# A change to a kernel

A Trainium2 kernel in raw Bass. Each change is traced through the code before it is run; then its result is given, and at the end why.

## The inputs

From the reference program:

~~~python
D_MODEL = 1024
BATCH = 1
SEQ = 256
DEPTH = 2
D_MIX = D_MODEL
SSD_WIDTH = D_MIX // 2
SSD_HEAD_DIM = 64
SSD_HEADS = SSD_WIDTH // SSD_HEAD_DIM
SSD_GROUPS = 2
SSD_STATE = 64
SSD_CONV = 4
SSD_CONV_DIM = SSD_WIDTH + 2 * SSD_GROUPS * SSD_STATE
SSD_CHUNK = 128
DT_MIN = 0.001
DT_MAX = 0.1
HGRN_WIDTH = D_MIX // 4
HGRN_HEAD_DIM = 64
HGRN_HEADS = HGRN_WIDTH // HGRN_HEAD_DIM
HGRN_CHUNK = 16
GATE_FLOOR = 1e-30
RET_WIDTH = D_MIX // 4
RET_HEAD_DIM = 64
RET_HEADS = RET_WIDTH // RET_HEAD_DIM
RET_CHUNK = 128
ROPE_BASE = 10000.0
IN_WIDTHS = (SSD_WIDTH, SSD_CONV_DIM, SSD_HEADS,
             HGRN_WIDTH, HGRN_WIDTH, HGRN_WIDTH, HGRN_WIDTH,
             RET_WIDTH, RET_WIDTH, RET_WIDTH, RET_WIDTH)
D_IN = SSD_WIDTH + SSD_CONV_DIM + SSD_HEADS + 4 * HGRN_WIDTH + 4 * RET_WIDTH
N_GROUPS = 4
EXPERTS_PER_GROUP = 8
N_EXPERTS = N_GROUPS * EXPERTS_PER_GROUP
TOP_K = 2
D_EXPERT = D_MODEL // 4
ADA_SCALE = 0.5
EPS = 1e-6
N_MIXERS = 2
N_A = (DEPTH + 1) // 2
def setup_inputs(seed=0):
    out = dict(first_inputs(seed))
    for name, value in second_inputs(seed + 1).items():
        if name != "x":
            out[name + "_2"] = value
    return out
def setup_inputs(seed=0):
    import zlib
    import numpy as np
    out = dict(_drawn_inputs(seed))
    spreads = {}
    factors = {'norm_ffn_g': 2.729,
     'conv_b': 3.522,
     'ssd_norm_g': 4.012,
     'hgrn_lower_bounds': 6.0,
     'hgrn_norm_g': 6.261,
     'b_grp': 5.473,
     'b_exp': 3.978,
     'ffn_conv_b_2': 6.947,
     'rg_conv_b_2': 4.184,
     'rg_ba_2': 51.11,
     'rg_bx_2': 21.554,
     'gla_b_alpha_2': 8.0}
    for name, (base, spread) in spreads.items():
        noise = np.random.default_rng([zlib.crc32(name.encode()), seed]).standard_normal(out[name].shape)
        drawn = base * np.exp(spread * noise) if base else spread * noise
        out[name] = jnp.asarray(drawn.astype(out[name].dtype))
    for name, factor in factors.items():
        out[name] = (out[name] * factor).astype(out[name].dtype)
    return out
~~~

## The kernel

This version passes the check below. Parts that the changes do not touch are left out, as marked.

~~~python
from contextlib import ExitStack, nullcontext
import numpy as np
import concourse.bass as bass
from concourse import mybir
F32 = mybir.dt.float32
U32 = mybir.dt.uint32
ALU = mybir.AluOpType
ACT = mybir.ActivationFunctionType
AX = mybir.AxisListType
P = 128
D = 1024
T = 256
# ... lines 13 to 15 left out
SSD_HEADS, SSD_GROUPS, SSD_CONV = 8, 2, 4
# ... lines 17 to 34 left out
EXPERT_SLOTS, EXPERT_STEP = 48, 64
# ... lines 36 to 41 left out
COLS = {
# ... lines 43 to 46 left out
    "dt_bias": DEPTH, "a_log": DEPTH, "hgrn_norm_g": 2 * DEPTH,
# ... lines 48 to 51 left out
    "ident": P, "ones": P, "mean_256": P, "mean_head": P, "causal": TRI, "level_mask": len(LEVELS) * P,
# ... lines 53 to 66 left out
IN_WIDTHS = {"hf": 256, "hq": 256, "bc": 256, "dt": SSD_HEADS, "rq": 256, "xs0": 256, "rk": 256, "xs1": 256, "tok": 512,
# ... lines 68 to 89 left out
    def tick(self, *events):
        self.n += 1
        return self.mark(*events)
# ... lines 93 to 99 left out
    def then_inc(self, sem, n):
        return self
    def wait_ge(self, sem, n):
        return self
# ... lines 104 to 116 left out
def weight_order():
# ... lines 118 to 120 left out
    for l in range(DEPTH):
# ... lines 122 to 130 left out
        for key in main:
# ... lines 132 to 134 left out
            elif key in [("gate_up", l, p, 1) for p in MOE_ADA]:
# ... lines 136 to 148 left out
    def __init__(self, tensor, size, at=0):
        self.tensor, self.size, self.at = tensor, size, at
# ... lines 151 to 160 left out
class MixerSpace:
    def __init__(self, a, beside):
# ... lines 163 to 171 left out
        self.score, self.dec, self.gmat = take(2, TRI), take(2, TRI), take(2, TRI)
# ... lines 173 to 199 left out
        a.at = mark
# ... lines 201 to 244 left out
                       self.both[:, n % 2, :].rearrange("p (n t) -> p n t", **seg)]
    def both_t(self, n):
        return self.both[:, n % 2, :].rearrange("p (n t) -> p n t", t=T)
def two_stacks_kernel(nc, weights, table, x_in, out):
    with ExitStack() as ctx:
        def sb(name, cols):
            return ctx.enter_context(nc.sbuf_tensor(name, [P, cols], F32))
        def sem(name):
            return ctx.enter_context(nc.semaphore(name))
        RING_UNITS, ADA_UNITS = 8, 2
        ARENA = 16928
        ring = sb("weight_ring", (RING_UNITS + ADA_UNITS) * UNIT)
        tab = sb("parameter_table", N_COLS)
        x = sb("residual", KT * T)[:, :].rearrange("p (k t) -> p k t", t=T)
        h = sb("normed", KT * T)[:, :].rearrange("p (k t) -> p k t", t=T)
        arena = sb("arena", ARENA)
        mods = sb("modulations", 4 * 48)
        small = sb("gains", 8 + 8 + 16)
        rstd = sb("rstd", T)[:, :]
        rstd_final = sb("rstd_final", T)[:, :]
        final = sb("final_weights", 16)
# ... lines 266 to 271 stand in the diff
        s_table, s_later, s_x, s_out = sem("s_table"), sem("s_table_later"), sem("s_x"), sem("s_out")
        s_ring = [sem(f"s_ring{i}") for i in range(RING_UNITS)]
        s_ada_ring = [sem(f"s_ada_ring{i}") for i in range(ADA_UNITS)]
        PE = Signal(sem("s_tensor"), places)
        V = Signal(sem("s_vector"), places)
        S = Signal(sem("s_scalar"), places)
        G = Signal(sem("s_gpsimd"), places)
        ADA = Signal(sem("s_ada_vector"), places)
        GATE_UP = Signal(sem("s_gate_up"), places)
        DOWN = Signal(sem("s_down"), places)
        SIGNALS = (PE, V, S, G, ADA, GATE_UP, DOWN)
        counting = [True]
        def at(*event):
            if counting[0]:
                return places.get(event, (s_out, 1))
            return places[event]
        order = weight_order()
        sizes = chunk_sizes()
        assert sorted(map(str, order)) == sorted(map(str, sizes))
        where, reuse, landing, number = [], [], [], {key: k for k, key in enumerate(order)}
# ... lines 292 to 319 left out
        def col(name, i=0, n=1, parts=P):
            o = OFFSET[name] + i
            return tab[0:parts, o:o + n]
        mix = MixerSpace(Arena(arena, ARENA), squares_flat)
# ... lines 324 to 330 left out
        ident, ones = col("ident", 0, P), col("ones", 0, P)
        mean_all, mean_256, mean_head = col("mean_all", 0, P), col("mean_256", 0, P), col("mean_head", 0, P)
        dt_u, dt_e, dt, cum = [mix.dts[:, n, :] for n in range(4)]
# ... lines 334 to 356 left out
        def mix_bank(u):
            return banks[{"z0": 2, "z1": 0}.get(u, ROT["mix"][UNITS.index(u) % 2])]
        def tensor_program(pe):
            def feature_bank(w, m0, ncols, rhs, nk, bank, *events, norm=None):
                tiles = -(-ncols // P)
                ms, ks = range(m0, min(m0 + 2, tiles)), range(nk)
                for m, k in [(m, k) for m in ms for k in ks] if norm is None else [(m, k) for k in ks for m in ms]:
                    width = min(P, ncols - m * P)
# ... lines 365 to 369 left out
                    ins = pe.matmul(bank[0:width, (m - m0) * T:(m - m0 + 1) * T], w[:, k, m * P:m * P + width], rhs[:, k, :],
                                    start=start, stop=(k == nk - 1), skip_group_check=norm is not None)
# ... lines 372 to 389 left out
            def keep_going(bank, count, width=T):
                for _ in range(count):
                    pe.matmul(bank[:, 0:width], mean_all, tab[:, 0:width], start=True, stop=True)
# ... lines 393 to 395 left out
            def weighted_values(bank, rows, cols, v, g384, *events):
                pe.matmul(bank[rows, cols:cols + T], v[0], g384[:, 0:T], start=True, stop=False)
                pe.matmul(bank[rows, cols + P:cols + T], v[1], g384[:, T:TRI], start=False,
                          stop=True).then_inc(*PE.tick(*events))
            def level_products(lv, n, pair):
# ... lines 401 to 407 left out
                for i in range(count):
                    for g, members, blocks in groups:
                        b, m = blocks[i // len(members)], members[i % len(members)]
                        tile, row, rows = lv.heads[m]
                        ins = pe.matmul(banks[pair(n)[g]][:, i * P:(i + 1) * P], lhs[row:row + rows, tile, b * P:b * P + P],
                                        rhs[row:row + rows, tile, t0[b]:t0[b] + P], start=True, stop=True)
                        if i == count - 1:
                            ins.then_inc(*PE.tick(("level", lv.tag, n, g)))
            def in_halves(l):
                first = piece(("in", l, UNITS[0]), KT)
                pe.wait_ge(*landed("in", l, UNITS[0]))
                feature_bank(first, 0, 2 * P, h, KT, mix_bank(UNITS[0]), ("in", l, UNITS[0]), ("used", "in", l, UNITS[0]),
                             norm=NORM_OF["mix", l])
                yield
                for n, u in enumerate(UNITS):
                    if n == 0:
                        continue
                    tokens = u in ("tok0", "tok1")
                    key = ("in", l, "tok" if tokens else u)
                    w = piece(key, KT)
                    bank = mix_bank(u)
                    pe.wait_ge(*landed(*key))
                    if u == "z0":
                        pe.wait_ge(*at("decayed", l, RET_HEADS - 1))
                    elif n >= 2:
                        pe.wait_ge(*at("in_free", l, "hg" if u == "z1" else UNITS[n - 2]))
# ... lines 434 to 440 stand in the diff
                            else:
                                ins = pe.matmul(bank[0:width, part * T:(part + 1) * T], w[:, k, part * P:part * P + width],
                                                h[:, k, :], start=(k == 0), stop=(k == KT - 1))
                        if part == parts - 1:
                            ins.then_inc(*PE.tick(("in", l, u), *[("used", *key)] * (u != "tok0")))
                        yield
            def mixer(l):
                settle_stage(("mix", l))
                halves = in_halves(l)
                lv = hg_levels[l]
                def project(n=1):
                    for _ in range(n):
                        next(halves)
                def level(n):
                    if n < 0:
                        pe.wait_ge(*at("in_free", l, "hq"))
                        pe.wait_ge(*at("hk", l))
# ... lines 458 to 463 stand in the diff
                    pe.wait_ge(*at("cum", l))
                    for n, (src, b) in enumerate(((cum, 0), (cum, 1), (dt, 0), (dt, 1))):
                        ins = pe.matmul(banks[3][:, n * 8:(n + 1) * 8], src[0:8, b * P:(b + 1) * P], ident[0:8, 0:8],
                                        start=True, stop=True)
                    ins.then_inc(*PE.tick(("turned", l)))
                def ssd_scores():
                    pe.wait_ge(*at("conv", l, 4))
                    for grp in range(2):
                        pe.wait_ge(*at("level_placed", lv.tag, 7, grp))
                        r = slice(64 * grp, 64 * grp + 64)
                        bank = banks[4 + grp]
                        pe.matmul(bank[:, 0:T], mix.conv[r, 4, 0:P], mix.conv[r, 5, :], start=True, stop=True)
                        pe.matmul(bank[:, T:TRI], mix.conv[r, 4, P:T], mix.conv[r, 5, P:T], start=True,
                                  stop=True).then_inc(*PE.tick(("ssd_score", l, grp)))
                def turn_xs():
                    pe.wait_ge(*at("conv", l, 2))
                    for b in range(2):
                        pe.wait_ge(*at("score", l, b))
                        for m in range(4):
                            ins = pe.transpose(banks[4 + b][:, m * P:(m + 1) * P], mix.conv[:, m, b * P:(b + 1) * P], ident)
                        ins.then_inc(*PE.tick(("xs_turned", l, b)))
                def spread_cum(n):
                    pe.wait_ge(*at("cols8", l)) if n == 0 else pe.wait_ge(*at("spread_read", l, n - 1))
                    pe.matmul(banks[3][:, 0:T], ident[0:8, n:n + 1].broadcast_to([8, P]), cum[0:8, :], start=True,
                              stop=True).then_inc(*PE.tick(("spread", l, n)))
                def ssd_values(n):
                    if n == 0:
                        pe.wait_ge(*at("xs_tok", l, 1))
                    pe.wait_ge(*at("gmat", l, n))
                    rows = slice(64 * (n % 2), 64 * (n % 2) + 64)
                    weighted_values(banks[4 + n // 4], rows, (n // 2 % 2) * T,
                                    [mix.xs_tok[:, b, n * HEAD:(n + 1) * HEAD] for b in range(2)],
                                    mix.gmat[:, n % 2, :], ("ssd", l, n))
                def retention_scores(n):
# ... lines 498 to 504 left out
                    for j in range(2):
                        pe.matmul(bank[:, 0:T], mix.rk[r, j, 0:P], mix.rq[r, j, :], start=(j == 0), stop=(j == 1),
                                  tile_position=(32 * n, 0))
                    for j in range(2):
                        ins = pe.matmul(bank[:, T:TRI], mix.rk[r, j, P:T], mix.rq[r, j, P:T], start=(j == 0),
                                        stop=(j == 1), tile_position=(32 * n, 0))
# ... lines 511 to 514 left out
                                        [mix.v_tok[:, b, v_at + n * HEAD:v_at + (n + 1) * HEAD] for b in range(2)],
                                        scores[:, n, :], (event, l, n))
                def hgrn_values():
                    pe.wait_ge(*at("in_free", l, "tok1"))
                    for g in range(2):
                        pe.wait_ge(*at("level_placed", lv.tag, 7, g))
                    head_values(0, mix.scores, "hg_out")
                def retention_values():
                    pe.wait_ge(*at("head_copy", l, 0))
                    pe.wait_ge(*at("decayed", l, 3))
                    head_values(256, mix.rs, "ret_out")
                def head_mean(n):
                    if n == 0:
                        pe.wait_ge(*at("spread_read", l, SSD_HEADS - 1))
                    pe.wait_ge(*at("head_sq", l, n))
                    pe.matmul(banks[3 + 4 * n][:, :], mean_head, (mix.hk, mix.rk)[n].rearrange("p a t -> p (a t)"),
                              start=True, stop=True).then_inc(*PE.tick(("head_ms", l, n)))
                project(4)
                level(-1)
                project()
# ... lines 535 to 540 stand in the diff
                turned()
                level(3)
                project()
                level(4)
                project()
                level(5)
                project()
                level(6)
                project()
                level(7)
                project()
                ssd_scores()
                project()
                spread_cum(0)
                project()
                spread_cum(1)
                project()
                turn_xs()
                spread_cum(2)
                retention_scores(0)
# ... lines 561 to 592 left out
                def out_bank(g, ks):
                    w = piece(("out", l, g // 2), KT)
                    for j in range(2):
                        m = 4 * (g // 2) + 2 * (g % 2) + j
                        for k in ks:
                            src = mix.o[:, k, :] if k < 4 else mix.mixed[:, k - 4, :]
                            ins = pe.matmul(mix_out(m), w[:, k, m % 4 * P:(m % 4 + 1) * P], src,
                                            start=(j == 0 and k == 4), stop=(k == 3), skip_group_check=True)
# ... lines 601 to 621 left out
            def gathered_experts(l):
# ... lines 623 to 641 left out
                def turn_weights(g):
                    pe.wait_ge(*at("w_pick", l, g))
                    for q in range(PAIRS):
                        ins = pe.transpose(misc[:, q * P:(q + 1) * P], mo.w_pick[:, q * P:(q + 1) * P], ident)
                    ins.then_inc(*PE.tick(("w_turned", l, g)))
                def turn_pick(i):
                    for n in range(2):
                        for b in range(2):
                            ins = pe.transpose(misc[:, n * T + b * P:n * T + (b + 1) * P],
                                               mo.pick[:, b, (2 * i + n) * P:(2 * i + n + 1) * P], ident)
                    ins.then_inc(*PE.tick(("pick_turned", l, i)))
                def beside(p):
# ... lines 654 to 665 left out
                    elif p % PAIRS == 1:
# ... lines 667 to 676 left out
                    elif p % PAIRS == 2:
# ... lines 678 to 688 left out
                    elif g + 1 < N_GROUPS:
# ... lines 690 to 695 left out
                def gate_up(p, c):
# ... lines 697 to 705 left out
                    for kk in range(2):
                        k = 2 * c + kk
                        for j in range(2):
                            rows = (2 * q + j) * EXPERT_SLOTS
                            ins = pe.matmul(bank[64 * j:64 * j + 64, :], mo.gath[:, half, k, rows:rows + EXPERT_STEP],
                                            wv[:, 2 * kk + j, :], start=(k == 0), stop=(k == KT - 1))
                    ins.then_inc(*GATE_UP.tick(("used", *key), *[("gate_up", l, p)] * (c == 3)))
                def turn_hid(p):
# ... lines 714 to 716 left out
                    for f in range(2):
                        ins = pe.transpose(banks[6][:, f * P:(f + 1) * P], mo.hid[:, f * P:(f + 1) * P], ident)
# ... lines 719 to 743 left out
                def scatter(i, groups):
                    for j in range(2):
                        m = 2 * i + j
                        for n in groups:
                            ins = pe.matmul(moe_out(m), mo.y_group[n][:, m * P:(m + 1) * P],
                                            mo.pick_t[:, n, :], start=(n == 0 and j == 0), stop=(n == N_GROUPS - 1),
                                            skip_group_check=True)
# ... lines 751 to 790 left out
            def dense_experts(l):
                pe.wait_ge(*at("h_tok", l))
                for b in range(2):
                    pe.wait_ge(*at("combined", l))
                    ins = pe.transpose(banks[1][0:32, b * P:(b + 1) * P], mo.cmb[:, b, :], ident)
                ins.then_inc(*PE.tick(("comb_turned", l)))
                pe.wait_ge(*at("comb_t", l))
                for e in range(0, N_EXPERTS, 2):
# ... lines 799 to 801 left out
                    for j in range(2):
                        ins = pe.matmul(banks[i][:, j * T:(j + 1) * T], ident[0:32, e + j:e + j + 1].broadcast_to([32, P]),
# ... lines 804 to 806 left out
                for e in range(N_EXPERTS + 1):
                    if e < N_EXPERTS:
# ... lines 809 to 813 left out
                        for base, bank in ((0, banks[0]), (FE, banks[1])):
# ... lines 815 to 825 left out
                            elif e % 2 == 0:
# ... lines 827 to 829 left out
                    if e > 0:
# ... lines 831 to 835 left out
                        for f in range(2):
                            for m in range(KT):
                                ins = pe.matmul(moe_out(m), wv[:, f, m * P:(m + 1) * P], mo.d_hid[:, j % 2, f, :],
                                                start=(j == 0 and f == 0 and m % 2 == 0),
                                                stop=(j == N_EXPERTS - 1 and f == 1), skip_group_check=True)
                        ins.then_inc(*DOWN.tick(("d_down", l, j), ("used", *key)))
            def moe(l):
# ... lines 843 to 851 left out
                for b in range(2):
                    for c in range(2):
                        for k in range(4):
                            ins = pe.transpose(banks[2 + 2 * b + c][:, k * P:(k + 1) * P],
                                               h[:, 4 * c + k, b * P:(b + 1) * P], ident)
# ... lines 857 to 899 left out
            def project_out(stage, name, src, norm, ready):
                for c in range(2):
                    key = (name, 0, c)
                    pe.wait_ge(*landed(*key))
                    for half in range(2):
# ... lines 905 to 907 left out
                        else:
                            w = piece(key, KT)
                            for k in range(KT):
                                pe.wait_ge(*at(ready, k // 2))
                                for m in range(2):
                                    ins = pe.matmul(banks[0][:, m * T:(m + 1) * T], w[:, k, m * P:(m + 1) * P], src[:, k, :],
                                                    start=(k == 0 and m == 0), stop=(k == KT - 1), skip_group_check=True)
# ... lines 915 to 956 left out
            def gla():
# ... lines 958 to 961 left out
                for k in range(KT):
# ... lines 963 to 967 left out
                    for m in range(2):
                        last = pe.matmul(banks[0][:, m * T:(m + 1) * T], first[:, k, m * P:(m + 1) * P], h[:, k, :],
                                         start=(k == 0 and m == 0), stop=(k == KT - 1), skip_group_check=True)
# ... lines 971 to 1079 left out
        def vector_program(vec):
# ... lines 1081 to 1083 left out
            def tt(o, a, b, op, *events):
                prev()
                vec.tensor_tensor(o, a, b, op).then_inc(*V.tick(*events))
            def ts(o, a, s1, s2, op0, op1, *events):
                prev()
                if s2 is None:
                    vec.tensor_scalar(o, a, s1, None, op0).then_inc(*V.tick(*events))
                else:
                    vec.tensor_scalar(o, a, s1, s2, op0, op1).then_inc(*V.tick(*events))
# ... lines 1093 to 1098 left out
            def copy(o, a, *events):
                prev()
                vec.tensor_copy(o, a).then_inc(*V.tick(*events))
# ... lines 1102 to 1104 left out
            def scan(o, a, b, *events):
                prev()
                vec.tensor_tensor_scan(o, a, b, 0.0, ALU.mult, ALU.add).then_inc(*V.tick(*events))
# ... lines 1108 to 1113 left out
            def ada(j, parts=range(4)):
                name, l, i = ADA_KEYS[j]
                row = col("c" if name == "ada" else "c_2", 0, D)
                if j % 24 == 0 and 0 in parts:
                    vec.wait_ge(*at("c_act", j // 24))
                for m in parts:
                    key = (name, l, i, m // 2)
                    w = piece(key, 2)[:, m % 2, :]
                    if m % 2 == 0 or m == parts[0]:
# ... lines 1123 to 1126 left out
                if 3 in parts:
# ... lines 1128 to 1130 left out
                    vec.tensor_tensor(tile, tile, bias, ALU.add).then_inc(*ADA.tick(("ada", j)))
            def modulated_norm(n, m, gain, scale_at, known):
                gain1 = small[:, 0:8]
                vec.wait_ge(*at("ada", known))
                stt(gain1, m[:, scale_at:scale_at + 8], col("one"), gain, ALU.add, ALU.mult)
# ... lines 1136 to 1138 left out
            def conv_taps(bank, outs, weight_of, taps, first, *events):
                vec.wait_ge(*at(*first))
                for j in range(2):
                    for tap in range(taps - 2, -1, -1):
                        d = taps - 1 - tap
                        stt(outs[j][:, d:], bank[:, j, 0:T - d], weight_of(j, tap), outs[j][:, d:], ALU.mult, ALU.add,
# ... lines 1145 to 1162 left out
            def level_place(lv, n, pair):
                mask = None
                if n < 0:
                    mask = tab[:, OFFSET["ident"]:OFFSET["ident"] + P].bitcast(U32)
                elif n < 7:
                    o = OFFSET["level_mask"] + n * P
                    mask = tab[:, o:o + P].bitcast(U32)
                for g, members, blocks in lv.of(n):
# ... lines 1171 to 1174 left out
                    if n == 7:
                        data = banks[pair(n)[g]][:, 0:count * P].rearrange("p (n t) -> p n t", t=P)
                        copy(some[:, :, P:T], data, event)
# ... lines 1178 to 1201 left out
            def mixer(l):
# ... lines 1203 to 1205 left out
                def chunk(i, parts=range(4)):
                    ada(12 * l + i, parts)
                later = iter([(i, parts) for i in range(6, 13) for parts in ((0, 1), (2, 3))])
                def more(n=1):
                    for _ in range(n):
                        chunk(*next(later))
                def taps(u):
                    m = CONV_AT[u]
                    conv_taps(pairs(mix_bank(u)), [mix.conv[:, m + j, :] for j in range(2)],
                              lambda j, tap: col("conv_w", (l * SSD_CONV + tap) * 6 + m + j), SSD_CONV,
                              ("conv_first", l, u), ("in_free", l, u), ("conv_taps", l, u))
                def gates():
                    vec.wait_ge(*at("hf_gate", l))
                    for j in range(2):
                        ts(mix.hk[:, j, :], mix.hk[:, j, :], lower[:, 4 + 2 * l + j:5 + 2 * l + j],
                           lower[:, 2 * l + j:2 * l + j + 1], ALU.mult, ALU.add)
                    ts(mix.log_f[:, :, :], mix.hk[:, :, :], GATE_FLOOR, None, ALU.max, None, ("forget", l))
                    ts(mix.hk[:, :, :], mix.hk[:, :, :], -1.0, 1.0, ALU.mult, ALU.add, ("hk", l))
                    vec.wait_ge(*at("log_f", l))
                    ts(mix.log_f[:, :, :], mix.log_f[:, :, :], -float(np.log(LN_SHIFT)), None, ALU.add, None)
# ... lines 1226 to 1233 stand in the diff
                    vec.wait_ge(*at("dt_log", l))
                    stt(dt[0:8, :], dt_u[0:8, :], 0.0, dt_e[0:8, :], ALU.max, ALU.add)
                    ts(dt_e[0:8, :], dt[0:8, :], neg_a, -1.0, ALU.mult, ALU.mult)
                    scan(cum[0:8, :], mix.ones_row[0:8, :], dt_e[0:8, :], ("cum", l))
                def cols8():
                    vec.wait_ge(*at("turned", l))
                    copy(mix.cols8[:, :, :].rearrange("p a b -> p (a b)"), banks[3][:, 0:32], ("cols8", l))
                def masked_scores():
                    for grp in range(2):
                        vec.wait_ge(*at("ssd_score", l, grp))
                        tt(mix.score[:, grp, :], banks[4 + grp][:, 0:TRI], col("causal", 0, TRI), ALU.mult,
                           ("score", l, grp))
                def gmat(n):
                    grp, s2 = n // 4, n % 2
                    vec.wait_ge(*at("decay", l, n))
                    if n >= 2:
                        vec.wait_ge(*at("ssd", l, n - 2))
                    stt(mix.gmat[:, s2, 0:T], mix.score[:, grp, 0:T], mix.cols8[:, 2, n:n + 1], mix.dec[:, s2, 0:T],
                        ALU.mult, ALU.mult)
                    stt(mix.gmat[:, s2, T:TRI], mix.score[:, grp, T:TRI], mix.cols8[:, 3, n:n + 1], mix.dec[:, s2, T:TRI],
                        ALU.mult, ALU.mult, ("gmat", l, n))
                def decayed(n):
                    vec.wait_ge(*at("ret_score", l, n))
                    tt(mix.rs[:, n, :], banks[(7, 2)[n % 2]][:, 0:TRI], col("ret_decay", n * TRI, TRI), ALU.mult, ("decayed", l, n))
                def head_squares(n):
                    copy_, sq_ = ((mix.hq, mix.hk), (mix.rq, mix.rk))[n]
                    vec.wait_ge(*at("head_copy", l, n))
                    tt(sq_[:, :, :], copy_[:, :, :], copy_[:, :, :], ALU.mult, ("head_sq", l, n))
                def head_gated(n):
                    vec.wait_ge(*at("in_free", l, ("hg", "rg")[n]))
                    data, gate = ((mix.hq, mix.sig_hg), (mix.rq, mix.silu_rg))[n]
                    tt(data[:, :, :], data[:, :, :], gate[:, :, :], ALU.mult)
                def head_normed(n):
                    vec.wait_ge(*at("head_rstd", l, n))
                    if n == 0:
                        for j in range(2):
                            stt(mix.mixed[:, j, :], mix.hq[:, j, :], col("hgrn_norm_g", 2 * l + j), mix.hk[:, j, :], ALU.mult,
                                ALU.mult)
                    else:
                        tt(mix.mixed[:, 2:4, :], mix.rq[:, :, :], mix.rk[:, :, :], ALU.mult, ("mixed", l))
                chunk(4)
                gates()
                if l == 0:
                    vec.wait_ge(s_later, 16)
                levels = leveled_scores(lv, level_pair)
                next(levels)
                taps("bc")
                next(levels)
                steps()
                next(levels)
                decays()
                next(levels)
                next(levels)
                cols8()
                taps("xs0")
                next(levels)
                next(levels)
                next(levels)
                chunk(5, (0,))
                for _ in levels:
                    pass
                chunk(5, (1,))
                taps("xs1")
                masked_scores()
                chunk(5, (2, 3))
                gmat(0)
                gmat(1)
# ... lines 1301 to 1303 left out
                gmat(2)
                more()
                decayed(1)
                gmat(3)
# ... lines 1308 to 1310 left out
                gmat(4)
                decayed(3)
                head_squares(0)
                gmat(5)
                more()
                gmat(6)
                more()
                more()
                gmat(7)
# ... lines 1320 to 1324 left out
                vec.wait_ge(*at("ssd", l, SSD_HEADS - 1))
                for m in range(4):
                    stt(mix.o[:, m, :], mix.conv[:, m, :], col("ssd_d", 4 * l + m), half_bank(8 + m), ALU.mult, ALU.add)
# ... lines 1328 to 1344 left out
                for g in range(4):
                    vec.wait_ge(*at("out", l, g))
                    for j in range(2):
                        m = 2 * g + j
                        stt(x[:, m, :], mix_out(m), m_[:, 16 + m:17 + m], x[:, m, :], ALU.mult, ALU.add,
# ... lines 1350 to 1353 left out
            def gathered_experts(l):
# ... lines 1355 to 1358 left out
                def sent(g, bank):
                    vec.wait_ge(*at("sent", l, g))
                    copy(mo.sent, bank[:, 0:4], ("sent_copy", l, g))
                    ts(picked, numbers, mo.sent[:, 0:1], None, ALU.is_equal, None)
                    stt(picked, numbers, mo.sent[:, 1:2], picked, ALU.is_equal, ALU.add, ("pick2", l, g))
                def weigh():
                    ts(mo.w_pick, slots, mo.sent[:, 0:1], mo.sent[:, 2:3], ALU.is_equal, ALU.mult)
                    ts(mo.w_tmp, slots, mo.sent[:, 1:2], mo.sent[:, 3:4], ALU.is_equal, ALU.mult)
                def weighed(g):
                    tt(mo.w_pick, mo.w_pick, mo.w_tmp, ALU.add, ("w_pick", l, g))
                def h_group(g, c):
                    vec.wait_ge(*at("group_rows", l, g, c))
                    copy(mo.h_group[:, 512 * c:512 * (c + 1)], misc[:, :], ("h_group", l, g, c))
                def gathered(g, half, i, bank):
                    vec.wait_ge(*at("gather", l, g, half, i))
                    copy(mo.gath[:, half, 2 * i:2 * i + 2, 0:HALF_SLOTS], pairs(bank)[:, :, 0:HALF_SLOTS], ("gathered", l, g, half, i))
# ... lines 1375 to 1378 left out
                def y_pair(p):
                    vec.wait_ge(*at("down", l, p))
                    copy(mo.y_pair[:, 512:1024], banks[3][:, :], ("y_pair", l, p, 1))
                def hid_t(p):
                    vec.wait_ge(*at("hid_turned", l, p))
                    copy(mo.hid_t, banks[6][:, 0:FE].rearrange("p (f t) -> p f t", t=P), ("hid_t", l, p))
                def y_group(g):
                    vec.wait_ge(*at("spread_pair", l, 4 * g + 3, 1))
                    copy(mo.y_group[g][:, 512:1024], banks[1][:, :], ("y_group", l, g, 1))
                def chunk(p, parts):
                    if p in MOE_ADA:
                        ada(12 * (l + 1) + 2 + MOE_ADA.index(p), parts)
# ... lines 1391 to 1396 left out
                for p in range(N_PAIRS + 1):
# ... lines 1398 to 1407 left out
                    if p % PAIRS == 0:
                        vec.wait_ge(*at("w_turned", l, g))
                        copy(mo.w_pick_t[:, g % 2, :, :], misc[:, :].rearrange("p (q t) -> p q t", t=P), ("w_pick_t", l, g))
                    elif p % PAIRS == 2 and g + 1 < N_GROUPS:
# ... lines 1412 to 1416 left out
                    elif p % PAIRS == 1:
                        gathered(g, 1, 3, misc)
                    elif p % PAIRS == 2 and g + 1 < N_GROUPS:
                        h_group(g + 1, 1)
                    elif p % PAIRS == 3 and g + 1 < N_GROUPS:
# ... lines 1422 to 1428 left out
            def dense_experts(l):
# ... lines 1430 to 1432 left out
                tt(mo.top_rank[:, :, 0, :], mo.top_rank[:, :, 0, :], mo.top_rank[:, :, 1, :], ALU.add)
# ... lines 1434 to 1437 left out
                copy(mo.comb_t[0:32, :], banks[1][0:32, 0:T], ("comb_t", l))
# ... lines 1439 to 1456 left out
            def moe(l):
# ... lines 1458 to 1468 left out
                for b in range(2):
                    tt(lg[:, b, :], banks[b][:, 0:36], col("b_route", l * 36, 36), ALU.add)
                first_max(eq4[:, :, :], lg[:, :, 0:4], gmx[:, :, :], 4, eq4[:, :, :], col("rank4", 0, 4), ("group_hot", l))
                in_group(lg[:, :, 4:36].rearrange("p b (g e) -> p b g e", e=8))
                reduce(ing[:, :, :], by_expert, ALU.add)
                first_max(first, ing[:, :, :], top[:, :, 0:1], 8, first, col("rank8", 0, 8))
                stt(tmp8[:, :, :], first, -BIG, ing[:, :, :], ALU.mult, ALU.add)
                first_max(second, tmp8[:, :, :], top[:, :, 1:2], 8, second, col("rank8", 0, 8))
                tt(tmp8[:, :, :], first, second, ALU.add)
# ... lines 1478 to 1482 left out
                reduce(w1[:, :, 0:1], ex[:, :, 0:4], ALU.add)
                vec.wait_ge(*at("top_exp", l))
                ts(w1[:, :, 1:2], top[:, :, 2:3], 1.0, None, ALU.add, None)
# ... lines 1486 to 1488 left out
                copy(w1[:, :, 2:4], mo.send[:, :, 2:4])
# ... lines 1490 to 1492 left out
                ts(overflow[:, :], mo.cmb[:, 0, 0:1], 0.0, None, ALU.is_gt, None, ("overflow", l))
                ranks = banks[1][:, 0:72].rearrange("p (b n) -> p b n", b=2)
                tt(mo.rank[:, :, :], ranks[:, :, 32:36], col("group_base", 0, 4).unsqueeze(1).broadcast_to([P, 2, 4]),
                   ALU.add)
                tt(mo.rank[:, :, :], mo.rank[:, :, :], eq4[:, :, :], ALU.mult)
                reduce(mo.slot[:, :, :], mo.rank[:, :, :], ALU.add)
                for b in range(2):
                    ts(mo.pick[:, b, :], col("slot_no", 0, N_SLOTS), mo.slot[:, b, :], None, ALU.is_equal, None,
                       *[("pick", l)] * b)
                in_group(ranks[:, :, 0:32].rearrange("p b (g e) -> p b g e", e=8))
                reduce(mo.rank8[:, :, :], by_expert, ALU.add)
                tt(mo.rank8[:, :, :], mo.rank8[:, :, :], col("expert_base", 0, 8).unsqueeze(1).broadcast_to([P, 2, 8]),
                   ALU.add)
# ... lines 1506 to 1508 left out
                reduce(mo.send[:, :, 0:2], mo.top_rank[:, :, :, :], ALU.add, ("slot", l))
# ... lines 1510 to 1515 left out
                def join(m, done, event):
                    vec.wait_ge(*at(*done))
                    stt(x[:, m, :], moe_out(m), m_[:, 40 + m:41 + m], x[:, m, :], ALU.mult, ALU.add, (event, norm, m))
# ... lines 1519 to 1538 left out
            def residual(n, y):
                inv = rstd.unsqueeze(1).broadcast_to([P, 2, T])
                vec.wait_ge(*at("rstd", n))
                for g in range(4):
                    tiles = slice(2 * g, 2 * g + 2)
                    tt(y[:, tiles, :], y[:, tiles, :], inv, ALU.mult)
                    tt(x[:, tiles, :], x[:, tiles, :], y[:, tiles, :], ALU.add, ("x", n + 1, 2 * g), ("x", n + 1, 2 * g + 1))
            def rglru():
# ... lines 1547 to 1551 left out
                ts(sp[:, 8:16], lam, -1.0, 0.0, ALU.mult, ALU.max)
                tt(sp[:, 8:16], sp[:, 8:16], sp[:, 0:8], ALU.add)
                ts(sp[:, 0:8], sp[:, 8:16], -RG_C, None, ALU.mult, None)
                ts(sp[:, 8:16], sp[:, 8:16], RG_C, None, ALU.mult, None, ("rg_sp",))
# ... lines 1556 to 1560 left out
                for part in range(2):
                    tiles = slice(4 * part, 4 * part + 4)
                    vec.wait_ge(*at("rg_tanh", 2 * part + 1))
                    ts(rg.gate[:, tiles, :], rg.mult[:, tiles, :], 2.0, TANH_FLOOR, ALU.mult, ALU.max, ("rg_floor", part))
# ... lines 1565 to 1591 left out
            def gla():
# ... lines 1593 to 1596 left out
                copy(gl.z[0:GLA_RANK, :], banks[4][0:GLA_RANK, 0:T], ("gla_z_copy",))
                vec.wait_ge(*at("gla_alpha"))
                for m in range(4):
                    ts(gl.lgt[:, m, :], half_bank(10 + m), col("gla_b_alpha", m), None, ALU.add, None, ("gla_lgt",))
# ... lines 1601 to 1603 left out
                ts(gl.lgt[:, :, :], gl.lgt[:, :, :], 1.0 / GLA_TAU, None, ALU.mult, None)
# ... lines 1605 to 1643 left out
                V.mark(("end", "v", "ffn", l))
            lb, tmp4 = col("hgrn_lb", 0, 4), lower[:, 8:16]
            vec.wait_ge(s_table, 16)
            tt(tmp4[:, 0:2], lb[:, 0:2], lb[:, 2:4], ALU.max)
            tt(lower[:, 0:2], lb[:, 0:2], tmp4[:, 0:2], ALU.subtract)
            tt(lower[:, 2:4], lb[:, 2:4], tmp4[:, 0:2], ALU.subtract, ("lower_diff",))
            for j in range(4):
                ada(j)
            V.mark(("end", "v", "start", 0))
            def lower_bounds():
                vec.wait_ge(*at("lower_exp"))
                tt(tmp4[:, 0:2], lower[:, 0:2], lower[:, 2:4], ALU.add)
                recip(tmp4[:, 2:4], tmp4[:, 0:2])
                tt(lower[:, 0:2], lower[:, 0:2], tmp4[:, 2:4], ALU.mult)
                tt(lower[:, 2:4], lower[:, 2:4], tmp4[:, 2:4], ALU.mult)
                tt(lower[:, 2:4], lower[:, 0:2], lower[:, 2:4], ALU.add)
                tt(lower[:, 2:4], lower[:, 2:4], lower[:, 0:2], ALU.subtract)
                tt(lower[:, 0:2], lower[:, 0:2], lower[:, 0:2], ALU.subtract)
                ts(lower[:, 4:8], lower[:, 0:4], -1.0, 1.0, ALU.mult, ALU.add)
            for l in range(DEPTH):
# ... lines 1664 to 1669 stand in the diff
                mixer(l)
                modulated_norm(2 * l + 1, mod(l), col("norm_ffn_g", 8 * l, 8), 32, 12 * l + 11)
                moe(l)
            modulated_norm(5, mod(2), final[:, 8:16], 8, 27)
            vec.wait_ge(*at("rstd", 4))
            for k in range(KT):
                stt(x[:, k, :], x[:, k, :], col("final_g", k), rstd_final, ALU.mult, ALU.mult)
            rglru()
            modulated_norm(7, mod(2), col("norm_g_2", 16, 8), 32, 33)
            conv_ffn(0)
            modulated_norm(9, mod(3), col("norm_g_2", 32, 8), 8, 47)
            gla()
            modulated_norm(11, mod(3), col("norm_g_2", 48, 8), 32, 47)
            conv_ffn(1)
        def scalar_program(sc):
            def prev():
                if S.n:
                    sc.wait_ge(*S.now())
            def act(o, a, func, *events, scale=1.0, bias=None):
                b = bias if bias is not None else 0.0
                if bias is None and func != ACT.Copy:
                    b = col("zero", parts=a.shape[0])
                prev()
                sc.activation(o, a, func, bias=b, scale=scale).then_inc(*S.tick(*events))
            def copy(o, a, *events):
                prev()
                sc.activation(o, a, ACT.Copy, bias=0.0, scale=1.0).then_inc(*S.tick(*events))
# ... lines 1697 to 1725 left out
            def mixer(l):
# ... lines 1727 to 1730 left out
                def first_tap(u):
                    m = CONV_AT[u]
                    conv_first(pairs(mix_bank(u)), [mix.conv[:, m + j, :] for j in range(2)],
# ... lines 1734 to 1739 left out
                def evacuate(u, dst, func=None):
                    sc.wait_ge(*at("in", l, u))
                    if func is None:
                        copy(dst, pairs(mix_bank(u)), ("in_free", l, u))
                    else:
                        act(dst, pairs(mix_bank(u)), func, ("in_free", l, u))
                def tokens(u):
                    sc.wait_ge(*at("in", l, u))
                    copy(mix.v_tok[:, int(u[-1]), :], mix_bank(u)[:, :], ("in_free", l, u))
                def decay(n):
                    dec = mix.dec[:, n % 2, :]
                    sc.wait_ge(*at("spread", l, n))
                    if n >= 2:
                        sc.wait_ge(*at("gmat", l, n - 2))
                    act(dec[:, 0:T], banks[3][:, 0:T], ACT.Relu, scale=-1.0, bias=mix.cols8[:, 0, n:n + 1])
                    act(dec[:, T:TRI], banks[3][:, P:T], ACT.Relu, ("spread_read", l, n), scale=-1.0,
                        bias=mix.cols8[:, 1, n:n + 1])
                    act(dec, dec, ACT.Exp, ("decay", l, n), scale=-1.0)
                sc.wait_ge(*at("in", l, "hf"))
                act(mix.hk[:, :, :], pairs(mix_bank("hf")), ACT.Sigmoid, ("hf_gate", l), ("in_free", l, "hf"))
                sc.preload_act_table_set("natural_log")
                sc.wait_ge(*at("forget", l))
                act(mix.log_f[:, :, :], mix.log_f[:, :, :], ACT.Ln, ("log_f", l), scale=LN_SHIFT)
                logs()
                if l == 0:
                    sc.wait_ge(s_later, 16)
                act(neg_a, col("a_log", l, parts=8), ACT.Exp)
                evacuate("hq", mix.hq[:, :, :])
# ... lines 1768 to 1773 stand in the diff
                act(dt_e[0:8, :], dt_e[0:8, :], ACT.Ln, ("dt_log", l), bias=col("one", parts=8))
                evacuate("rq", mix.rq[:, :, :])
                next(exps)
                next(exps)
                next(exps)
                first_tap("xs0")
                next(exps)
                evacuate("rk", mix.rk[:, :, :])
                next(exps)
                sc.preload_act_table(ACT.Silu)
                conv_silu("bc")
                first_tap("xs1")
                conv_silu("xs0")
                conv_silu("xs1")
                logs()
                decay(0)
                decay(1)
                tokens("tok0")
                for b in range(2):
                    sc.wait_ge(*at("xs_turned", l, b))
                    copy(mix.xs_tok[:, b, :], banks[4 + b][:, :], ("xs_tok", l, b))
                decay(2)
                tokens("tok1")
                decay(3)
                sc.wait_ge(*at("hg_out", l, 3))
                copy(mix.hq[:, :, :], pairs(banks[6]), ("head_copy", l, 0))
# ... lines 1800 to 1806 left out
                copy(mix.rq[:, :, :], pairs(banks[6]), ("head_copy", l, 1))
# ... lines 1808 to 1827 left out
            def gathered_experts(l):
                misc = banks[7]
                def gathered(g, half, i, bank):
                    sc.wait_ge(*at("gather", l, g, half, i))
                    copy(mo.gath[:, half, 2 * i:2 * i + 2, 0:HALF_SLOTS], pairs(bank)[:, :, 0:HALF_SLOTS], ("gathered", l, g, half, i))
                def h_group(g, bank):
                    sc.wait_ge(*at("group_rows", l, g, 0))
                    copy(mo.h_group[:, 0:512], bank[:, :], ("h_group", l, g, 0))
# ... lines 1836 to 1840 left out
                def y_pair(p):
                    sc.wait_ge(*at("down", l, p))
                    copy(mo.y_pair[:, 0:512], banks[2][:, :], ("y_pair", l, p, 0))
                def y_group(g):
                    sc.wait_ge(*at("spread_pair", l, 4 * g + 3, 0))
                    copy(mo.y_group[g][:, 0:512], banks[0][:, :], ("y_group", l, g, 0))
# ... lines 1847 to 1849 left out
                for p in range(N_PAIRS + 1):
# ... lines 1851 to 1859 left out
                    elif p % PAIRS == 3 and g + 1 < N_GROUPS:
# ... lines 1861 to 1865 left out
                    elif p % PAIRS == 1 and g < 2:
                        sc.wait_ge(*at("pick_turned", l, g))
                        copy(mo.pick_t[:, 2 * g:2 * g + 2, :], pairs(misc), ("pick_t", l, g))
                    elif p % PAIRS == 2 and g + 1 < N_GROUPS:
                        h_group(g + 1, misc)
                    elif p % PAIRS == 3 and g + 1 < N_GROUPS:
# ... lines 1872 to 1874 left out
            def dense_experts(l):
                for e in range(0, N_EXPERTS, 2):
                    sc.wait_ge(*at("comb_spread", l, e))
                    copy(mo.comb[:, e:e + 2, :], pairs(banks[2 + e // 2 % 2][:, :]), ("comb", l, e))
# ... lines 1879 to 1883 left out
            def moe(l):
                settle_stage(("moe", l))
                sc.wait_ge(*at("group_hot", l))
                copy(mo.chosen[:, :, 32:36], mo.eq4[:, :, :], ("chosen_group", l))
                for b in range(2):
                    for c in range(2):
                        sc.wait_ge(*at("h_turned", l, b, c))
                        copy(mo.h_tok[:, b, 512 * c:512 * c + 512], banks[2 + 2 * b + c][:, :], ("h_tok", l))
# ... lines 1892 to 1974 left out
            def gla():
# ... lines 1976 to 1979 left out
                def evacuations():
                    for u, i in enumerate(GLA_UNITS[:8]):
# ... lines 1982 to 1984 left out
                        if i == 1:
                            copy(gl.k[:, 2 * half:2 * half + 2, :], pairs(bank[:, :]), free)
                        elif i == 0:
# ... lines 1988 to 1990 left out
                        else:
                            copy(gl.v_tok[:, half, 512 * (i - 2):512 * (i - 1)], bank[:, :], free)
# ... lines 1993 to 2010 left out
                for n in range(GLA_HEADS):
                    sc.wait_ge(*at("gla_out", 2 * n + 1))
                    copy(gl.o[:, 2 * n:2 * n + 2, :], pairs(banks[n][:, :]), ("gla_copied", n))
# ... lines 2014 to 2084 left out
        def gpsimd_program(pool):
# ... lines 2086 to 2088 left out
            def tt(o, a, b, op, *events):
                prev()
                pool.tensor_tensor(o, a, b, op).then_inc(*G.tick(*events))
# ... lines 2092 to 2096 left out
            def add_squares(n):
                for k in (2, 4):
                    pool.wait_ge(*at("sq", n, k + 1))
                    tt(squares[:, 0:2, :], squares[:, 0:2, :], squares[:, k:k + 2, :], ALU.add, *[("sq_sum", n)] * (k == 4))
            def mixer(l):
# ... lines 2102 to 2107 left out
                for u, r in (("rq", mix.rq), ("rk", mix.rk)):
# ... lines 2109 to 2112 left out
                    tt(r[:, 1, :], mix.rb[:, 0, :], mix.ra[:, 1, :], ALU.add, ("rotated", l))
# ... lines 2114 to 2170 left out
def kernel(**inputs):
# ... lines 2172 to 2194 left out
    parts = {
# ... lines 2196 to 2203 left out
        "dt_bias": wide(i["ssd_dt_bias"].T), "a_log": wide(i["ssd_a_log"].T),
# ... lines 2205 to 2212 left out
        "ident": np.eye(P), "ones": np.ones((P, P)),
# ... lines 2214 to 2224 left out
    for name, width in COLS.items():
        assert parts[name].shape == (P, width), (name, parts[name].shape, width)
    table = np.concatenate([np.asarray(parts[name], np.float32) for name in COLS], axis=1)
# ... lines 2228 to 2281 left out
~~~

## The check

Each version is built for the chip and then run in the instruction-level simulator with its race detector on. The run must end, and the outputs must be finite and agree with the reference within bounds. A version can fail by a data race, a semaphore race, a deadlock, NaN or inf, wrong values, a read of memory that it has not written, or a refusal by the build. The simulator fills memory that was never written with NaN and refuses most reads of bytes that still belong to an earlier tile.

## Change 1, to the kernel above

~~~diff
--- before.py
+++ after.py
@@ -266,6 +266,7 @@
         squares_flat = sb("squares", KT * T)
         squares = squares_flat[:, :].rearrange("p (k t) -> p k t", t=T)
         lower = sb("lower_bound", 4 * DEPTH + 8)
+        fold = sb("fold", SSD_HEADS)
         overflow = ctx.enter_context(nc.sbuf_tensor("overflow", [P, 1], mybir.dt.int32))
         banks = [ctx.enter_context(nc.psum_tensor(f"bank{i}", [P, 512], F32)) for i in range(8)]
         places = {}
@@ -434,7 +435,11 @@
                     parts, width = (1, IN_WIDTHS[u]) if u == "dt" else (2, P)
                     for part in range(parts):
                         for k in range(4 * part, 4 * part + 4) if tokens else range(KT):
-                            if tokens:
+                            if u == "dt":
+                                rows = 32 * (k % 4)
+                                ins = pe.matmul(bank[rows:rows + width, 0:T], w[:, k, :], h[:, k, :], start=(k < 4),
+                                                stop=(k >= 4), skip_group_check=True, tile_position=(0, rows))
+                            elif tokens:
                                 b = int(u[-1])
                                 ins = pe.matmul(bank[:, :], h[:, k, b * P:(b + 1) * P], w[:, k, :], start=(k == 0),
                                                 stop=(k == KT - 1))
@@ -458,6 +463,12 @@
                     else:
                         pe.wait_ge(*at("level_factors", lv.tag, n))
                     level_products(lv, n, level_pair)
+                def fold_steps():
+                    if l == 0:
+                        pe.wait_ge(*at("fold"))
+                    pe.wait_ge(*at("dt_parts", l))
+                    pe.matmul(mix_bank("dt")[0:SSD_HEADS, T:2 * T], fold[:, :], mix.gmat[:, 0, 0:T], start=True,
+                              stop=True).then_inc(*PE.tick(("dt_folded", l)))
                 def turned():
                     if l == 0:
                         pe.wait_ge(s_later, 16)
@@ -535,6 +546,7 @@
                 level(0)
                 project(2)
                 level(1)
+                fold_steps()
                 project()
                 level(2)
                 project()
@@ -1226,8 +1238,8 @@
                     for j in range(2):
                         scan(mix.cum_f[:, j, :], mix.ones_row, mix.log_f[:, j, :])
                 def steps():
-                    vec.wait_ge(*at("in", l, "dt"))
-                    ts(dt_u[0:8, :], mix_bank("dt")[0:8, 0:T], col("dt_bias", l, parts=8), None, ALU.add, None,
+                    vec.wait_ge(*at("dt_folded", l))
+                    ts(dt_u[0:8, :], mix_bank("dt")[0:8, T:2 * T], col("dt_bias", l, parts=8), None, ALU.add, None,
                        ("in_free", l, "dt"))
                     stt(dt_e[0:8, :], dt_u[0:8, :], -1.0, dt_u[0:8, :], ALU.mult, ALU.max, ("dt_abs", l))
                 def decays():
@@ -1664,6 +1676,9 @@
                 modulated_norm(2 * l, mod(l), col("norm_mix_g", 8 * l, 8), 8, 12 * l + 3)
                 if l == 0:
                     lower_bounds()
+                    tt(fold[:, :], ident[:, 0:8], ident[:, 32:40], ALU.add)
+                    tt(fold[:, :], fold[:, :], ident[:, 64:72], ALU.add)
+                    tt(fold[:, :], fold[:, :], ident[:, 96:104], ALU.add, ("fold",))
                     tt(final[:, 0:8], col("final_g", 0, 8), col("final_g", 0, 8), ALU.mult)
                     ts(final[:, 0:8], final[:, 0:8], EPS, 1.0 / D, ALU.add, ALU.mult, ("final_weights",))
                     tt(final[:, 8:16], col("final_g", 0, 8), col("norm_g_2", 0, 8), ALU.mult)
@@ -1768,6 +1783,8 @@
                 next(exps)
                 next(exps)
                 first_tap("bc")
+                sc.wait_ge(*at("in", l, "dt"))
+                copy(mix.gmat[:, 0, 0:T], mix_bank("dt")[:, 0:T], ("dt_parts", l))
                 next(exps)
                 sc.wait_ge(*at("dt_abs", l))
                 act(dt_e[0:8, :], dt_e[0:8, :], ACT.Exp, scale=-1.0)
~~~

### Trace

1. The hunks in order.
 - Buffers: adds SBUF tensor `fold`, [128, 8] fp32, 32 bytes per partition.
 - `in_halves`: for `dt`, eight matmuls go to `bank[rows:rows+8, 0:T]` with rows 0/32/64/96 and `tile_position=(0, rows)`.
 - `fold_steps`: PE waits `("fold",)` when l is 0, then `("dt_parts", l)`. It multiplies `fold` by `mix.gmat[:, 0, 0:T]` into the dt bank's partitions 0-7, columns 256-511, and ticks `dt_folded`.
 - PE order: `fold_steps()` sits after `level(1)`.
 - `steps`: the vector wait moves from `("in", l, "dt")` to `dt_folded`, and the read moves to columns T:2T.
 - Vector start: three adds build `fold` from columns 0, 32, 64 and 96 of `ident`, before `mixer(0)`.
 - Scalar: waits `("in", l, "dt")` and copies the bank's first half, all 128 partitions, into `gmat` slot 0.

2. Accumulation. For k = 0..3, `start=(k < 4)` is true and each matmul opens a different 32-partition quadrant. k = 4 returns to rows 0 with start false, and k = 7 ends at rows 96. The Trainium skill's PSUM page says that a first matmul clears written bits over the bank in the quadrants it writes. The start of k = 1 therefore leaves the bits of k = 0 alone, and k = 4 adds to k = 0. M is 8 and N is 256 fp32, which is 1 KiB of a 2 KiB bank. The output's start partition equals the column position for all four values. Column tiles may share a bank on disjoint partitions.

3. Operand shape. `w[:, k, :]` replaces `w[:, k, 0:8]`. It fits if `piece` gives 8 columns per k, as `IN_WIDTHS` says for `dt`. The body of `piece` is left out, so no fault is claimed.

4. Are the 96 partitions that dt does not write readable? With units in the order of `IN_WIDTHS` (hf, hq, bc, dt), dt is index 3 and shares its rotating bank with hq, index 1. Both parts of hq wrote 128 partitions over all 512 columns. Clearing bits leaves that data, so partitions 8-31, 40-63 and so on hold finite numbers. Rows 8-31 of `fold` are zero, and zero times a finite value adds nothing. Row 32+j has its one in column j, so the four partial sums combine correctly, given a correct `fold`.

5. Bank order around the fold. The scalar copy waits for `("in", l, "dt")`. The fold matmul waits for `dt_parts`, ticked by that copy. The vector read waits for `dt_folded` and then ticks `in_free` for dt. No two engines meet in this bank through these accesses. The fold's start clears bits in quadrant 0 only, after the partials are in SBUF.

6. Does the new wait chain close a cycle? `yield` stands inside `for part`, so `project` counts halves. `project(4)` gives hf, hq part 0, hq part 1, bc part 0. The next `project()` gives bc part 1. `project(2)` after `level(0)` gives dt and rq part 0. Then come `level(1)` and `fold_steps()`. The next projection is rq part 1, and xs0 part 0 follows `level(2)`. xs0 has n = 5 and waits for `in_free` of `UNITS[3]`, dt. The fold is issued before that wait, so this edge does not deadlock.

7. Vector reaches `steps()` after two `next(levels)`. `level(1)` must complete on PE without a later vector step. Who ticks `level_factors` for level 1 is in left-out lines. Scalar has run `next(exps)` twice by then. Nothing printed shows a cycle.

8. Scratch. `gmat` slot 0 is next written by vector `gmat(0)`, after `steps()` waited for `dt_folded`, so the fold's read is finished. Whether an early mixer buffer overlays `gmat` depends on takes which are left out. It stays open.

9. Who writes `ident` before `fold` reads it? `ident` is `col("ident", 0, P)`, a slice of `tab`. The table arrives under two semaphores, `s_table` and `s_later`. Vector waits `s_table` at the start. Its visible `s_later` wait is inside `mixer(0)`: `chunk(4)`, `gates()`, `if l == 0: vec.wait_ge(s_later, 16)`, and only then `level_place`, whose n < 0 mask is `ident`. The new adds run after `lower_bounds()` and before `mixer(l)`, hence before that wait.

10. Is `ident` in the early part? `turned()` on PE says `if l == 0: pe.wait_ge(s_later, 16)`, and its matmuls read `cum`, `dt` and `ident`. Of these only `ident` comes from the table. Scalar likewise waits for `s_later` before `col("a_log", ...)`. In `COLS`, `a_log` stands before `ident`, and `table` is concatenated in that order. With a prefix split, `ident` lies in the later part.

11. Could another wait order it? Printed vector waits before the adds are `s_table`, `c_act`, `lower_exp` and the norm's `ada`. Scalar's own `s_later` wait comes in its mixer, after its wait for `forget`, which vector produces after the adds. That route cannot help. Waits on landed weights do not help either: before the adds vector awaits those of `ada(0)` to `ada(3)`, which come by other DMAs, and nothing printed puts these behind the DMA of the later part. The adds at `tt(fold[:, :], ident[:, 0:8], ident[:, 32:40], ALU.add)` read bytes that an unawaited DMA writes.

12. Consequences. PE's `at("fold")` orders only `fold` itself. If the DMA is late, the adds read unwritten bytes and `fold` carries NaN. If it is early, the values are right but still unordered. `final_g` and `norm_g_2` are also read at this spot, but their place in the table is left out and the `s_later` waits say nothing about them.

13. Weighing. PSUM groups, bank order and projection order hold on the printed lines, while the `gmat` overlay and the producer of level factors stay unseen. The unordered read of `ident` against the later table DMA exists on every schedule and comes at the start of layer 0, before the first dt projection is folded. The forecast is a data race on the parameter table, with an unwritten read as its form only if the DMA happens to be late.

Verdict before the run: it fails with a data race (chance of passing: 7 in 100).

### Result

The version read memory that it had not written, or went out of bounds.

~~~text
RuntimeError: Attempt to read data for sbuf tensor parameter_table (id: 7) accessed memory that's uninitialized
~~~

## Why change 1 failed

Another version passed the same check. Against the failing version:

~~~diff
--- before.py
+++ after.py
@@ -1287,6 +1287,9 @@
                 gates()
                 if l == 0:
                     vec.wait_ge(s_later, 16)
+                    tt(fold[:, :], ident[:, 0:8], ident[:, 32:40], ALU.add)
+                    tt(fold[:, :], fold[:, :], ident[:, 64:72], ALU.add)
+                    tt(fold[:, :], fold[:, :], ident[:, 96:104], ALU.add, ("fold",))
                 levels = leveled_scores(lv, level_pair)
                 next(levels)
                 taps("bc")
@@ -1676,9 +1679,6 @@
                 modulated_norm(2 * l, mod(l), col("norm_mix_g", 8 * l, 8), 8, 12 * l + 3)
                 if l == 0:
                     lower_bounds()
-                    tt(fold[:, :], ident[:, 0:8], ident[:, 32:40], ALU.add)
-                    tt(fold[:, :], fold[:, :], ident[:, 64:72], ALU.add)
-                    tt(fold[:, :], fold[:, :], ident[:, 96:104], ALU.add, ("fold",))
                     tt(final[:, 0:8], col("final_g", 0, 8), col("final_g", 0, 8), ALU.mult)
                     ts(final[:, 0:8], final[:, 0:8], EPS, 1.0 / D, ALU.add, ALU.mult, ("final_weights",))
                     tt(final[:, 8:16], col("final_g", 0, 8), col("norm_g_2", 0, 8), ALU.mult)
~~~

The message names `parameter_table`, the buffer `tab`. The likely reader is the first added line, `tt(fold[:, :], ident[:, 0:8], ident[:, 32:40], ALU.add)`, since the repair moves only the three `fold` adds.

`ident` is `col("ident", 0, P)`, a slice of `tab`. Vector has awaited `s_table` but reaches `vec.wait_ge(s_later, 16)` only inside `mixer(0)`, after `chunk(4)` and `gates()`. The adds ran before `mixer(l)`. When they executed, the later DMA had not landed in those columns, so the simulator stopped at the read.

The deciding rule comes from the code and a skill page. The code brings the table in under two semaphores, and the Trainium skill's DMA page says that once the full increment of a DMA's completion semaphore has arrived, its data has landed.

Moving the adds directly below the `s_later` wait cures the fault. It orders the reads, and PE still waits `("fold",)` before using the result. The move does not merely silence the check.

A chip is exposed too: nothing holds Vector back, so stale SBUF bytes could enter `fold` and corrupt every folded dt (not run).

The trace in hindsight. Steps 9 to 11 reached the cause; steps 12 and 13 drew the wrong symptom. Step 13 said "an unwritten read as its form only if the DMA happens to be late" and ranked a data race first, assuming without checking that the DMA would have been issued, and perhaps landed, by then. The printed placement pointed the other way: Vector does not ask for the later part until `chunk(4)` and `gates()` are done, PE not until `turned()`, Scalar not until after `forget`. The adds come ahead of all three, straight after `lower_bounds()`, so lateness could not be set aside. How the DMA is issued is not printed.

Step 12 also said `fold` "carries NaN". This checker refuses the uninitialized read itself, so no NaN travels onward.

The recounts in steps 2, 4 and 6 hold: eight matmuls over four quadrants, dt sharing the bank of hq, and the fold issued before xs0 waits for dt. The `gmat` overlay left open in step 8 stands unchanged in the passing version.

To carry over. When a change adds an early read of a constant table loaded in parts, find which part holds those columns and whether that engine has already waited for that part's semaphore. If the read precedes every printed wait for the part, check whether the DMA would have been issued by then; if not, rank a read of unwritten bytes above a race.
